# A change to a kernel

A Trainium2 kernel in raw Bass. Each change is traced through the code before it is run; then its result is given, and at the end why.

## The inputs

From the reference program:

~~~python
D_MODEL = 1024
BATCH = 1
SEQ = 512
DEPTH = 2
DEC_BATCH = 8
DEC_SEQ = 4
PAST_LEN = 512
PAGE_SIZE = 128
N_A_LAYERS = DEPTH // 2
N_B_LAYERS = DEPTH - N_A_LAYERS
D_FF = -(-8 * D_MODEL // (3 * 256)) * 256
CHUNK = 128
D_A = 2 * D_MODEL
A_GROUPS = 8
HEAD_DIM = 64
N_HEADS = D_MODEL // HEAD_DIM
N_KV_HEADS = 4
Q_PER_KV = N_HEADS // N_KV_HEADS
ROPE_DIM = HEAD_DIM // 4
ROPE_THETA = 500000.0
CMP_STRIDE = 16
CMP_LEN = 2 * CMP_STRIDE
SEL_BLOCK = 64
SEL_TOPK = 16
WINDOW = 512
Q_BLOCK = 128
N_BRANCH = 3
EPS = 1e-6
ATTN_SCALE = HEAD_DIM ** -0.5
kernel_name = 'yoco_gmlp_nsa_decode_step'
~~~

The reference program's inputs, by name, type and shape:

~~~text
x_prompt: float32 [1, 512, 1024]
x_sample: float32 [8, 4, 1024]
cache_kv_cmp: float32 [40, 128, 2, 4, 64]
cache_kv_slc: float32 [40, 128, 2, 4, 64]
state_kv_win: float32 [8, 512, 2, 4, 64]
page_table: int32 [8, 4]
norm_mix: float32 [2, 1024]
norm_ffn: float32 [2, 1024]
ffn_w_gate: float32 [2, 1024, 2816]
ffn_w_up: float32 [2, 1024, 2816]
ffn_w_down: float32 [2, 2816, 1024]
a_w_in: float32 [1, 1024, 4096]
a_ln_g: float32 [1, 2048]
a_ln_b: float32 [1, 2048]
a_w_spatial: float32 [1, 8, 128, 128]
a_b_spatial: float32 [1, 8, 128]
a_w_out: float32 [1, 2048, 1024]
kv_norm: float32 [1024]
kv_w: float32 [1024, 1536]
k_norm_cmp: float32 [64]
k_norm_slc: float32 [64]
k_norm_win: float32 [64]
cmp_pos_k: float32 [32, 64]
cmp_pos_v: float32 [32, 64]
cmp_w_k: float32 [32, 64, 64]
cmp_w_v: float32 [32, 64, 64]
b_w_in: float32 [1, 1024, 1072]
b_q_norm: float32 [1, 64]
b_w_out: float32 [1, 1024, 1024]
~~~

## The kernel

This version passes the check below. Parts that the changes do not touch are left out, as marked.

~~~python
import numpy as np
from collections import namedtuple
from contextlib import ExitStack
import concourse.bass as bass
from concourse import mybir
F32 = mybir.dt.float32
F32R = mybir.dt.float32r
I32 = mybir.dt.int32
ALU = mybir.AluOpType
ACT = mybir.ActivationFunctionType
AX = mybir.AxisListType
P = 128
D = 1024
KT = D // P
TP, NB, TS = 512, 8, 4
TD = NB * TS
T = TP + TD
HALF = T // 2
TT = TP // P + 1
# ... lines 20 to 23 left out
NH, NG, R, HD = 16, 4, 4, 64
# ... lines 25 to 28 left out
SUB, NCMP = 16, 31
# ... lines 30 to 35 left out
QT = TP // P
# ... lines 37 to 42 left out
A_HT = A_WL + 2 * KT * CW * 4
# ... lines 44 to 49 left out
C_ID, C_ONE, C_KEPT = 0, 128, 256
# ... lines 51 to 58 left out
def shape_constants():
# ... lines 60 to 85 left out
    half = HD // 8
    inv = (np.float32(500000.0) ** (-np.arange(half, dtype=np.float32) / np.float32(half))).astype(np.float32)
# ... lines 88 to 105 left out
        self.turn, self.at = i * per, self.n + per
# ... lines 107 to 113 left out
        self.unit = 0
        self.use = 0
        self.up = 0
    def take(self, items, units, up=0):
        at = (self.item, self.unit, self.use, self.up)
# ... lines 119 to 123 left out
def build_program(nc, x_prompt, x_sample, cache_kv_cmp, cache_kv_slc, state_kv_win, page_table,
# ... lines 125 to 129 left out
                  y_prompt, y_sample, kv_cmp_prompt, kv_cmp_sample, kv_slc_prompt, kv_slc_sample,
                  kv_win_prompt, kv_win_sample, a_v_sample):
    ctx = ExitStack()
    def at(name, addr, shape, dt=F32):
# ... lines 134 to 139 left out
    hT = at("hT", A_HT, [P, KT, T])
# ... lines 141 to 183 left out
    xtok = at("xtok", A_P1, [P, TT, D])
    few_v = at("few_v", A_P1 + 25856, [P, KT, TD])
    part_v = (at("part_vh", A_P1 + 26880, [P, 2, CW], F32R), at("part_vl", A_P1 + 28928, [P, 2, CW], F32R))
    few_k, few_q = (at(f"few_{n}", A_V + 34816 + 1024 * j, [P, KT, TD]) for j, n in enumerate("kq"))
# ... lines 188 to 199 left out
    qtok = at("qtok", A_P0, [P, TT, D])
# ... lines 201 to 210 left out
    crows = [at(f"crows{j}", a, [P, PAGES, 512]) for j, a in enumerate((A_RAW, A_RAW + 8192, A_WL, A_WL + 8192, A_WH + 8192))]
# ... lines 212 to 221 left out
    ecmp = [at(f"ecmp{j}", a, [P, NH, 32]) for j, a in enumerate((A_SG, A_SG + 2048, A_X + C_LATE * 4 + 1792, A_P1 + 32768))]
    kbd = kvtok[:, 3, 256:384].rearrange("p (a n) -> p a n", a=2)
    vcz = at("vcz", A_P0 + 16384, [P, NG, R, HD])
    PTs = [at(f"PTs{j}", a, [P, 2, PAST]) for j, a in enumerate((A_SG, A_P1 + 17408, A_P1 + 29696))]
# ... lines 226 to 228 left out
    PD = at("PD", A_P0, [P, 2 * (PAST + TD) + 32])
# ... lines 230 to 234 left out
    slots = [at(f"cache{j}", a, [P, 2, PAGES, 512])
             for j, a in enumerate((A_WH, A_WL, A_RAW, A_P2 + 30720, A_P2 + 8192, A_P2 + 30720 + 16384))]
    spare = at("spare", A_P0 + 11264, [P, PAGES, 512])
    sg2 = at("sg2", A_P2 + 17408, [P, 2, T])
    ytok = at("ytok", A_P2, [P, TT, D])
# ... lines 240 to 247 left out
    PS = ctx.enter_context(nc.psum_tensor("PS", [P, 8, 512], F32))
    ident = cst[:, C_ID:C_ID + P]
# ... lines 250 to 259 left out
    free = [sem("psum_slot0_free"), sem("psum_slot1_free")]
# ... lines 261 to 275 left out
    s_out = sem("outputs_stored")
# ... lines 277 to 307 left out
    y_tr, y_evd, y_eva = sem("y_transposed"), sem("y_stored_dve"), sem("y_stored_act")
# ... lines 309 to 312 left out
    PARTS = [4, 4, 4, 4, 6]
    FIRST = [sum(PARTS[:c]) for c in range(len(PARTS))]
    LAST = len(PARTS) - 1
    FFN_ORDER = [("up", 0)] + [x for c in range(LAST) for x in (("up", c + 1), ("down", c))] + [("down", LAST)]
    def take_ffn():
        got = {}
        for kind, c in FFN_ORDER:
            got[kind, c] = plan.take(PARTS[c], PARTS[c], up=PARTS[c]) if kind == "up" else plan.take(4, 4)
# ... lines 321 to 327 left out
    Item = namedtuple("Item", "n kind c j rs unit use up kn m after_seven")
    def ffn_items(l):
        found, m = [], 16 * l
        for kind, c in FFN_ORDER:
            item, unit, use, up = at_ffn[l][kind, c]
            for j in range(PARTS[c] if kind == "up" else 4):
                seven = kind == "up" and (c >= 2 or c == 1 and j >= 2)
                found.append(Item(item + j, kind, c, j, j % 2, unit + j, use + j // 2, up,
                                  KT if kind == "up" else PARTS[c], m if seven else None,
# ... lines 337 to 344 left out
    def ffn_pair(c):
        return (f1, f2)[c % 2]
# ... lines 347 to 415 left out
    OUTS = 16 * (NB + 1 + 5 + NB)
    def pair_of(c):
        return (act1, act2)[c % 2]
    def psum_u(ps, mt):
        return PS[:, 4 * ps + 2 * mt:4 * ps + 2 * mt + 2, 0:HALF]
# ... lines 421 to 424 left out
    def _(sp):
        def load_item(rs, n, src_lo, src_hi, kn=KT):
            sp.wait_ge(w_ready, n + 1)
            h = kn // 2
            sp.dma_start(raw[:, rs, 0:h, :], src_lo).then_inc(loaded[rs], 32)
            sp.dma_start(raw[:, rs, h:kn, :], src_hi).then_inc(loaded[rs], 32)
        def block_of(w, r0, kn, c):
            h = kn // 2 * P
            v = w[r0:r0 + kn * P, bass.ds(c, CW)]
# ... lines 434 to 439 left out
        def segment(at, w, turns, c0=0, r0=0, kn=KT, w_b=None):
            item = at[0]
            with sp.Fori(0, turns) as i:
                for s in range(2):
                    if w_b is None:
                        c = sp.snap(c0 + (2 * i + s) * CW)
                        src = block_of(w, r0, kn, c)
                    else:
                        c = sp.snap(c0 + i * CW)
                        src = block_of((w, w_b)[s], r0, kn, c)
                    n = sp.snap(item + 2 * i + s)
                    load_item(s, n, *src, kn=kn)
        def ffn(l):
            for kind, c in FFN_ORDER:
                if kind == "up":
                    segment(at_ffn[l][kind, c], ffn_w_gate[l], PARTS[c] // 2, c0=FIRST[c] * P, w_b=ffn_w_up[l])
                else:
                    segment(at_ffn[l][kind, c], ffn_w_down[l], 2, r0=FIRST[c] * P, kn=PARTS[c])
# ... lines 458 to 464 left out
        for j, g in enumerate((a_ln_g, a_ln_b)):
# ... lines 466 to 475 left out
        for b in range(NB):
            sp.dma_start(kv_win_sample[b, 0:PAST - TS], state_kv_win[b, TS:PAST]).then_inc(s_out, 16)
        segment(at_mix[1], a_w_in[0], 2, c0=D)
        sp.wait_ge(v_fin, 4 * TT)
        sp.dma_start(a_v_sample[0].rearrange("b t d -> (b t) d"), vt[0:TD, QT, :]).then_inc(s_out, 16)
        for c in range(2):
            segment(at_mixd[c], a_w_out[0], 2, r0=c * D)
        sp.wait_ge(up_done, at_mix[1][3] + 8)
        sp.dma_start(late[:, :], c_late).then_inc(s_late, 16)
        for j, g in enumerate((b_q_norm[0], k_norm_slc, k_norm_win)):
# ... lines 486 to 492 left out
        sp.dma_start(gw[:, :, :], b_w_in[0][:, D:D + 3 * NH].rearrange("(k p) n -> p k n", p=P)).then_inc(s_gw, 16)
        for j, w in enumerate((cmp_pos_k, cmp_pos_v)):
# ... lines 495 to 499 left out
        for dst, dst_s, br in ((kv_cmp_prompt, kv_cmp_sample, 0), (kv_slc_prompt, kv_slc_sample, 1),
                               (kv_win_prompt, None, 2)):
            sp.dma_start(dst[0].rearrange("(t p) a g d -> p t (a g d)", p=P),
                         kvtok[:, 0:QT, 512 * br:512 * br + 512]).then_inc(s_out, 16)
            if dst_s is not None:
                sp.dma_start(dst_s.rearrange("b t a g d -> (b t) (a g d)"),
                             kvtok[0:TD, QT, 512 * br:512 * br + 512]).then_inc(s_out, 16)
        for b in range(NB):
            sp.dma_start(kv_win_sample[b, PAST - TS:PAST].rearrange("t a g d -> t (a g d)"),
                         kvtok[TS * b:TS * b + TS, QT, 1024:1536]).then_inc(s_out, 16)
# ... lines 510 to 525 left out
        for j, w in enumerate((cmp_w_k, cmp_w_v)):
# ... lines 527 to 542 left out
        sp.wait_ge(s_out, OUTS)
# ... lines 544 to 555 left out
        for n in range(4):
            sp.wait_ge(w_ready, at_wo[0] + n + 1)
            if n == 2:
                sp.wait_ge(o_first, 1)
            v = b_w_out[0][:, n * CW:n * CW + CW].rearrange("(p g r d) n -> p g d r n", p=2, g=2, r=R)
            for g2 in range(2):
# ... lines 562 to 582 stand in the diff
                    for h in range(2):
                        mm = pe.matmul(PS[:, 4 * ps + 2 * mt + h, 0:HALF], W[:, rs, k, mt * P:mt * P + P],
                                       Xp[:, k * T + h * HALF:k * T + h * HALF + HALF],
                                       start=(k == 0 and W is wh and Xp is xh), stop=(k == kn - 1 and last))
                if k == kn - 1:
                    mm.then_inc(halves, 1)
            pe.wait_ge(w_ready, n + 3)
            if fresh is None:
                for mt in range(2):
# ... lines 592 to 597 stand in the diff
                pe.wait_ge(free[ps], 2 * use + 2)
                for k in range(kn):
                    pe.wait_ge(xn_ready, fresh + k + 1)
                    for mt in range(2):
                        products(mt, k)
                    if mid is not None and k == KT // 2:
                        mid()
        def item_b(rs, ps, n, use, X, kn=KT, fresh=None, mid=None, gated=False, alone=False):
            (xh, xl), few, part, f0, at_, use0, sel = X
            def products(t, k):
                a = k * T + t * P
                for Xp, W in ((xh, wh), (xh, wl), (xl, wh)):
                    mm = pe.matmul(PS[:, 4 * ps + t // 2, t % 2 * CW:t % 2 * CW + CW], Xp[:, a:a + P], W[:, rs, k, :],
                                   start=(k == 0 and W is wh and Xp is xh), stop=(k == KT - 1 and Xp is xl))
                return mm
            def partials(r=rs):
# ... lines 614 to 618 left out
            def gather():
# ... lines 620 to 622 left out
                pe.matmul(PS[0:TD, 4 * ps + 3, 0:CW], sel[:, :], part[0][:, rs, :], start=True, stop=False)
                return pe.matmul(PS[0:TD, 4 * ps + 3, 0:CW], sel[:, :], part[1][:, rs, :], start=False, stop=True)
            pe.wait_ge(w_ready, n + 3)
            if fresh == 0:
                pe.wait_ge(free[ps], 2 * use + 2)
# ... lines 628 to 637 left out
            elif fresh is None:
                if rs == 0:
# ... lines 640 to 644 left out
                pe.wait_ge(free[ps], 2 * use + 1)
                for t in range(QT):
                    for k in range(KT):
                        mm = products(t, k)
                    if t == QT - 2:
                        pe.wait_ge(free[ps], 2 * use + 2)
                        gather()
            else:
                pe.wait_ge(free[ps], 2 * use + 2)
                for k in range(KT):
                    pe.wait_ge(xn_ready, fresh + min(k + 2, KT))
                    for t in range(0, QT, 2):
                        products(t, k)
                if mid is not None:
                    mid()
# ... lines 660 to 666 left out
        def segment(item, at, turns, X, kn=KT, fresh=None, mid=None):
            done = 0
            if fresh is not None:
                item(0, 0, at[0], at[2], X, kn, fresh, mid)
                if mid is not None:
                    pe.wait_ge(*mid.read)
                if item is item_b:
                    item_b(1, 1, at[0] + 1, at[2], X, alone=True)
                else:
                    item(1, 1, at[0] + 1, at[2], X, kn)
                done = 1
            with pe.Fori(0, turns - done) as i:
                for s in range(2):
                    item(s, s, at[0] + 2 * (i + done) + s, at[2] + done + i, X, kn)
        def sum_squares(j, use):
            def mid():
                pe.wait_ge(acc_ready, KT * j)
                pe.wait_ge(free[1], 2 * use + 2)
                acc = sg[:, :, :].rearrange("p o t -> p (o t)")
                for t in range(TT):
                    m = P if t < QT else TD
                    mm = pe.matmul(PS[0:m, 6, t:t + 1], acc[:, t * P:t * P + m], ones[:, 0:1], start=True, stop=True)
                mm.then_inc(sum_done, 1)
            mid.read = (ms_ready, 4)
            return mid
        def spread_squares(j, use):
            def mid():
                pe.wait_ge(acc_ready, KT * j)
                pe.wait_ge(free[1], 2 * use + 2)
                for h in range(2):
                    mm = pe.matmul(PS[:, 4 + h, 0:HALF], ones, sg[:, 0, h * HALF:h * HALF + HALF], start=True, stop=True)
                mm.then_inc(r_sum, 1)
            mid.read = (r_ms, (j + 1) // 2)
            return mid
# ... lines 701 to 704 left out
        for n in range(2 * TT):
            t, half = n // 2, n % 2
            pe.wait_ge(s_x[t], 16)
            m = P if t < QT else TD
            if n == 2:
                pe.wait_ge(s_gain, 16 * 3)
                pe.wait_ge(st_set, 2)
                pe.transpose(PS[:, 3, 0:40], gtok[:, :], ident[0:40, 0:40]).then_inc(g_set, 1)
            if n >= 4:
                pe.wait_ge((x_evd, x_eva)[n % 2], (n - 4) // 2 + 1)
            for j in range(4):
                tr = pe.transpose(PS[:, 4 + n % 4, j * P:j * P + m], xtok[0:m, t, (4 * half + j) * P:(4 * half + j + 1) * P],
                                  ident[0:m, 0:m])
            tr.then_inc(x_tr, 1)
        pe.wait_ge(g_set, 2)
        segment(item_b, at_v, 4, (act0, few_v, part_v, 0, at_v[0], at_v[2], sel_v), fresh=0)
        def spread_and_turn():
# ... lines 722 to 727 left out
            for n in range(2):
                for j in range(4):
                    tr = pe.transpose(PS[:, 4 + n, j * P:j * P + P], wsraw[:, 4 * n + j, :], ident)
                tr.then_inc(x_tr, 1)
# ... lines 732 to 738 left out
        def mix_in(c, q, mid=None):
            item_a(q % 2, 0, at_mix[c][0] + q, at_mix[c][2] + q, act0, mid=mid)
# ... lines 741 to 757 left out
        mix_in(0, 0, mid=spread_and_turn)
# ... lines 759 to 763 left out
        mix_in(0, 1, mid=first_spatial)
# ... lines 765 to 769 left out
        for c in range(2):
            pe.wait_ge(up_done, at_mix[c][3] + 8)
            segment(item_a, at_mixd[c], 2, pair_of(c))
        def turn_out(t, k):
            if t < QT:
                return pe.transpose(PS[:, t, k % 4 * P:k % 4 * P + P], hT[:, k, t * P:t * P + P], ident)
            return pe.transpose(PS[0:TD, 4 + k // 4, k % 4 * P:k % 4 * P + P], hT[:, k, TP:T], ident)
        last_use = at_ffn[1]["down", LAST][2] + 1
        def turn_first_half():
            pe.wait_ge(free[0], 2 * last_use + 4)
            for t in range(QT):
# ... lines 781 to 786 stand in the diff
                for k in range(4):
                    for w, X, last in ((W[0][:, j, k, :], opH, False), (W[0][:, j, k, :], opL, False), (W[1][:, j, k, :], opH, True)):
                        mm = pe.matmul(PS[:, bank, 0:HALF], w, X[:, x, k, :],
                                       start=(k == 0 and not last and X is opH), stop=(k == 3 and last))
                return mm
            A, B = (wA, lA), (wB, lB)
# ... lines 793 to 796 left out
            else:
                pe.wait_ge(free[it.rs], 2 * it.use + 2)
# ... lines 799 to 806 left out
            if not it.after_seven:
                pe.wait_ge(free[1 - it.rs], 2 * it.use + 2 + 2 * it.rs)
            product(A, 3, 4, 4).then_inc(v_mm, 1)
            if it.after_seven:
                pe.wait_ge(free[1 - it.rs], 2 * it.use + 2 + 2 * it.rs)
            product(B, 2, 2, 5).then_inc(halves, 1)
            product(B, 0, 6, 6).then_inc(halves, 1)
        def ffn(l):
            for kind, c in FFN_ORDER:
                at = at_ffn[l][kind, c]
                if kind == "up" and c == 0:
                    segment(item_a, at, PARTS[c] // 2, act0, fresh=KT * (1, 4)[l], mid=spread_squares((1, 3)[l], at[2]))
                elif kind == "up":
                    for it in ffn_items(l):
                        if (it.kind, it.c) == (kind, c):
                            if it.m is None:
                                item_a(it.rs, it.rs, it.n, it.use, act0)
                            else:
                                item_seven(it)
                else:
                    pe.wait_ge(up_done, at_ffn[l]["up", c][3] + PARTS[c])
                    if c < LAST:
                        pe.wait_ge(v_jn, 2 * sevens_before(l, c + 2))
# ... lines 830 to 836 stand in the diff
        pe.wait_ge(f_sel, 6)
        segment(item_b, at_kv, 3, (act0, few_k, part_b, 8, at_kv[0], at_kv[2], sel_b), fresh=2 * KT, mid=sum_squares(2, at_kv[2]))
        pe.wait_ge(xn_ready, 4 * KT)
        pe.wait_ge(f_ready, 3)
        for q in range(NG):
            item_b(q % 2, q % 2, at_q[0] + q, at_q[2] + q // 2, (act1, few_q, part_b, 14, at_q[0], at_q[2], sel_b), gated=(q == 3))
# ... lines 843 to 861 left out
        for br in range(2):
            for p in range(2):
                bank = t_bank(n)
                c0 = 512 * (1 + br) + P * p
                for t in range(QT):
                    tr = pe.transpose(PS[:, bank, t * P:t * P + P], kvtok[:, t, c0:c0 + P], ident)
                tr.then_inc(t_done, 1)
                n += 1
        bank = t_bank(n)
        for br in range(2):
            for p in range(2):
                c0 = 512 * (1 + br) + P * p
                tr = pe.transpose(PS[:, bank, (2 * br + p) * TD:(2 * br + p + 1) * TD], kvtok[0:TD, QT, c0:c0 + P],
                                  ident[0:TD, 0:TD])
        tr.then_inc(t_done, 1)
        for t in range(TT):
            m = P if t < QT else TD
            tr = pe.transpose(PS[0:m, 7, t * 48:t * 48 + 48], gT[:, t * P:t * P + m], ident[0:3 * NH, 0:3 * NH])
        tr.then_inc(gate_tr, 1)
        def turn_queries(t, p, bank):
            m = P if t < QT else TD
            for r in range(R):
                tr = pe.transpose(PS[:, bank, r * P:r * P + m], qtok[0:m, t, (R * p + r) * P:(R * p + r + 1) * P],
                                  ident[0:m, 0:m])
            tr.then_inc(t_done, 1)
# ... lines 887 to 891 left out
        for p in range(2):
            for pg in range(PAGES):
                tr = pe.transpose(PS[:, p, pg * P:pg * P + P], kvtok[:, pg, P * p:P * p + P], ident)
        tr.then_inc(c_tr, 1)
# ... lines 896 to 902 left out
        for j in range(2):
            tr = pe.transpose(PS[:, 7, j * SUB:j * SUB + SUB], posr[:, j, :], ident[0:SUB, 0:SUB])
        tr.then_inc(c_ss, 1)
# ... lines 906 to 915 left out
        def cmp_turn(y, i):
# ... lines 917 to 923 left out
            for p in range(2):
                for pg in range(PAGES):
                    c0 = 256 * y + P * p
                    rows = kvtok[:, pg, c0:c0 + P] if y < 2 else crows[b % len(crows)][:, pg, 256 * (y % 2) + P * p:256 * (y % 2) + P * p + P]
                    tr = pe.transpose(PS[:, 2 * (m % 2) + p, pg * P:pg * P + P], rows, ident)
            tr.then_inc(c_tr, 1)
# ... lines 930 to 940 left out
        def values_turn(y, k):
# ... lines 942 to 944 left out
            for i in range(2 * k, 2 * min(k + 2, CHUNK_N[c])):
                tr = pe.transpose(PS[0:NCMP, vc_bank(c, k), P * (i - 2 * k):P * (i - 2 * k) + P],
                                  vcr[:, NCMP * i:NCMP * i + NCMP], ident)
            tr.then_inc(vc_tr, 1)
# ... lines 949 to 992 left out
        def block_turn():
            for j in range(QT):
# ... lines 995 to 997 left out
                for g in range(NG):
                    tr = pe.transpose(PS[:, 4 + j, g * P:g * P + P],
                                      ecmp[j][:, R * g:R * g + R, :].rearrange("p r n -> p (r n)"), ident)
                tr.then_inc(b_pt, 1)
# ... lines 1002 to 1020 left out
        def turn_probs(v):
# ... lines 1022 to 1024 left out
            for g2 in range(2):
# ... lines 1026 to 1031 left out
                for kt in range(qt + 1):
                    tr = pe.transpose(PS[:, 5 + n % 3, c0 + kt * P:c0 + kt * P + P],
                                      probs_at(v, g2)[:, kt * P:kt * P + P], ident)
                if u < WIDE or (g2 == 1 and (u < LAST_TILE or br == 1)):
                    tr.then_inc(a_pt, 1)
# ... lines 1037 to 1054 left out
        def d_keys(b, lo=0, hi=2):
# ... lines 1056 to 1058 left out
            for br in range(lo, hi):
                C = cached(b, br)
                for p in range(2):
                    if b >= 1:
                        pe.wait_ge((d_kd, d_ka)[p], 2 * (b - 1) + br + 1)
                    for pg in range(PAGES):
                        tr = pe.transpose(PS[:, 2 * br + p, pg * P:pg * P + P], C[:, pg, P * p:P * p + P], ident)
                    tr.then_inc(d_tr, 1)
# ... lines 1067 to 1092 left out
        def d_scores(bp):
            four = [(2 * bp + s, p, slice(64 * s + 32 * p, 64 * s + 32 * p + 32), slice(32 * p, 32 * p + 32))
# ... lines 1095 to 1110 left out
        def d_turn(bp):
            for copied_keys in (d_kd, d_ka):
                pe.wait_ge(copied_keys, min(4 * bp + 8, 2 * NB))
            for br in range(2):
                pe.wait_ge(d_ex, 5 * bp + br + 1)
                for pg in range(PAGES):
                    c0 = br * (PAST + TD) + pg * P
                    tr = pe.transpose(PS[:, br, pg * P:pg * P + P], PD[:, c0:c0 + P], ident)
                tr.then_inc(d_pt, 1)
            pe.wait_ge(d_ex, 5 * bp + 5)
            for br in range(2):
                c0 = br * (PAST + TD) + PAST
                pe.transpose(PS[0:TD, 2, br * P:br * P + P], PD[:, c0:c0 + TD], ident)
            c0 = 2 * (PAST + TD)
            pe.transpose(PS[0:NCMP, 2, 2 * P:3 * P], PD[:, c0:c0 + NCMP], ident).then_inc(d_pt, 1)
        def d_weigh(bp):
            if bp >= 1:
                pe.wait_ge(d_oh, 4 * bp)
            four = [(s, [cached(2 * bp + s, br) for br in range(2)], slice(64 * s + 32 * p, 64 * s + 32 * p + 32), P * p)
# ... lines 1130 to 1146 left out
        def d_back(bp):
            pe.wait_ge(d_oe, bp + 1)
            pe.transpose(PS[:, 7, 3 * P:4 * P], od[:, 0:P], ident).then_inc(d_ot, 1)
# ... lines 1150 to 1181 left out
            d_back(bp)
            if 2 * bp + 4 < NB:
                d_keys(2 * bp + 5)
        out_first(1)
        out_rest()
        pe.wait_ge(o_lo, 2 * KT)
# ... lines 1188 to 1205 stand in the diff
            return KTb[:, n // 2, n % 2, :], PS[:, bank, :]
        if n == 4:
            return knT[:, :, :, :].rearrange("p b g t -> p (b g t)"), PS[:, bank, 0:4 * TD]
        kind, n = divmod(n - TK, TQ)
        t, p = (n // 2, n % 2) if kind else (n % TT, n // TT)
# ... lines 1211 to 1215 left out
    def x_bank(n):
        t, half = n // 2, n % 2
        m = P if t < QT else TD
        return (hT[:, 4 * half:4 * half + 4, t * P:t * P + m],
                PS[:, 4 + n % 4, :].rearrange("p (k t) -> p k t", k=4)[:, :, 0:m])
    NORM_OUT = [[(0, act0)], [(16, act0)], [(32, act0), (8, act1)], [(24, act0)]]
    NORM_AT = [0, 8, 16, 32]
    def head_out(x, p, g2, bp):
        v = x[64 * g2:64 * g2 + 64, R * p:R * p + R, TP + 2 * TS * bp:TP + 2 * TS * (bp + 1)]
        return v.rearrange("q r (s t) -> q s r t", s=2)
# ... lines 1226 to 1234 stand in the diff
    @block.scalar
    def _(act):
        def split(rs, n, turn, unit=None, half=None, kn=KT):
            act.wait_ge(loaded[rs], 64 * (turn + 1))
            if unit is not None:
                act.wait_ge(halves, 2 * unit + 2)
            elif half is not None:
                act.wait_ge(halves, half)
            act.activation(wh[:, rs, 0:kn, :], raw[:, rs, 0:kn, :], ACT.Copy).then_inc(w_hi, 1)
        def segment(at, turns, evac, tail=True):
            item, unit, use, up = at
            def body(i, splits):
                for s in range(2):
                    evac(i, s, unit + 2 * i + s, use + i)
                    if splits:
                        split(s, item + 2 * i + s + 2, item // 2 + 1 + i, unit + 2 * i + s)
            with act.Fori(0, turns if tail else turns - 1) as i:
                body(i, True)
            if not tail:
                body(turns - 1, False)
        def partials(part, s, f):
            act.wait_ge(f_mm, f + 1)
            act.activation(part[0][:, s, :], PS[:, 4 * s + 2, 0:CW], ACT.Copy).then_inc(f_hi, 1)
# ... lines 1258 to 1281 left out
        def query_evac(i, s, unit, use):
            q = qtok[:, :, :].rearrange("p t (x r g d) -> p t x r g d", x=2, r=R, g=2)
            act.wait_ge(halves, 2 * unit + 1)
            for t in range(QT):
                ins = act.activation(q[:, t, i, :, s, :], PS[:, 4 * s + t // 2, t % 2 * CW:t % 2 * CW + CW]
                                     .rearrange("p (r d) -> p r d", r=R), ACT.Copy, scale=stats[:, C_RS + t:C_RS + t + 1])
            ins.then_inc(free[s], 1)
            act.wait_ge(halves, 2 * unit + 2)
            act.activation(q[:, QT, i, :, s, :], PS[:, 4 * s + 3, 0:CW].rearrange("p (r d) -> p r d", r=R),
                           ACT.Copy, scale=stats[:, C_RS + QT:C_RS + TT]).then_inc(free[s], 1)
        def none(i, s, unit, use):
            pass
        def high(X, g, k):
            act.activation(X[0][:, k * T:(k + 1) * T], hT[:, k, :], ACT.Copy, scale=gains[:, g + k:g + k + 1]).then_inc(xh_ready, 1)
        def last_segment(at, j):
            item, unit, use, up = at
            g, X = NORM_OUT[j][0]
            for m in range(4):
                i, s = m // 2, m % 2
                for mt in range(2):
                    act.wait_ge(free[s], 2 * (use + i) + mt + 3)
                    high(X, g, 2 * m + mt)
                    act.activation(xs[:, 2 * m + mt, :], hT[:, 2 * m + mt, :], ACT.Square).then_inc(sq_ready, 1)
# ... lines 1305 to 1321 left out
        def first_high(k, g):
            h = hT[:, k, 2 * P * g:(2 * P, T)[g]]
            act.activation(first(act0[0], k, g), h, ACT.Copy, scale=gains[:, k:k + 1]).then_inc((e_high, xh_ready)[g], 1)
        for t in range(TT):
            act.wait_ge(x_tr, 2 * t + 2)
            dst, src = x_bank(2 * t + 1)
            act.activation(dst, src, ACT.Copy).then_inc(x_eva, 1)
# ... lines 1329 to 1342 left out
        for t in range(TT):
            m = P if t < QT else TD
            act.activation(flat[0:m, t * D:(t + 1) * D], xtok[0:m, t, :], ACT.Square,
# ... lines 1346 to 1359 left out
        for c in range(2):
            item, unit, use, up = at_mix[c]
            for q in range(4):
# ... lines 1363 to 1368 left out
                split(q % 2, item + q + 2, (item + q) // 2 + 1, half=mix_half(c, q, 0, 1))
        segment(at_mixd[0], 2, none)
# ... lines 1371 to 1378 left out
        def operands_high(l, k):
            act.wait_ge(x_made, 4 * l + k + 1)
            act.activation(opH[:, 0, k, :], made[k % 2][:, 0, :], ACT.Copy)
            act.activation(opH[:, 1:7, k, :], made[k % 2][:, 2:8, :], ACT.Copy).then_inc(x_high, 1)
        def blocks_high(it, before):
            act.wait_ge(loaded[it.rs], 64 * (it.n // 2 + 1))
            act.wait_ge(halves, 2 * before.unit + 2)
            act.activation(whA[it.rs][:, 0:2, :, :].rearrange("p c k n -> p (c k) n"), raw[:, it.rs, :, 0:P],
                           ACT.Copy).then_inc(v_hi, 1)
        def first_sums_high(it):
            act.wait_ge(v_sum, 4 * it.m + 2)
            act.activation(whA[it.rs][:, 2:4, :, :], weight_sums(it)[0][:, :, :, :], ACT.Copy).then_inc(v_hi, 1)
        def other_sums_high(it):
            act.wait_ge(x_done, 4 * (it.m // 16 + 1))
            act.activation(whB[it.rs][:, 0, :, :], raw[:, it.rs, 4:KT, P:CW], ACT.Copy).then_inc(v_hi, 1)
            act.wait_ge(v_sum, 4 * it.m + 4)
            act.activation(whB[it.rs][:, 1:3, :, :], weight_sums(it)[1][:, :, :, :], ACT.Copy).then_inc(w_hi, 1)
        def first_out(it):
# ... lines 1397 to 1402 left out
            act.activation((sg if gate else ug)[:, 1, HALF:T], PS[:, 0, 0:HALF], ACT.Copy).then_inc(v_cp, 1)
        def products_high(it):
            X = ffn_pair(it.c)
            a = 2 * (it.j // 2) * T
            act.wait_ge(v_up, it.m + 1)
            act.activation(X[0][:, a:a + 2 * T], ug[:, :, :].rearrange("p m t -> p (m t)"), ACT.Copy).then_inc(v_uh, 1)
        def ffn(l):
            items = ffn_items(l)
            for e, it in enumerate(items[:-4]):
# ... lines 1412 to 1416 left out
                if ahead.m is None:
                    split(ahead.rs, ahead.n, ahead.n // 2, it.unit, kn=ahead.kn)
# ... lines 1419 to 1436 left out
            else:
                segment(at, 2, none, tail=False)
        spread_deviations(1)
        ffn(0)
        g, X = NORM_OUT[2][1]
# ... lines 1442 to 1445 left out
        segment_few(at_kv, 3, rows_evac(kvtok, ACT.Copy), part_b, 8, True)
# ... lines 1447 to 1454 left out
        def take(n):
            act.wait_ge(t_done, n + 1)
            dst, src = turned(n)
            act.activation(dst, src, ACT.Copy).then_inc(t_eva, 1)
        for q in range(NG):
# ... lines 1460 to 1465 left out
            if q == 0:
                act.wait_ge(s_gw, 16)
                act.activation(gwh[:, :, :], gw[:, :, :], ACT.Copy).then_inc(gw_hi, 1)
# ... lines 1469 to 1478 left out
            if q == 2:
                act.wait_ge(gate_mm, 1)
                for h in range(2):
                    act.activation(gT[:, h * HALF:h * HALF + HALF], PS[0:3 * NH, (2, 7)[h], 0:HALF], ACT.Copy).then_inc(gate_st, 1)
# ... lines 1483 to 1490 left out
        def cmp_rows(y, i):
# ... lines 1492 to 1494 left out
            for g2 in range(2 if groups_of(y)[i] in WHOLE else 1):
                for u in range(2):
                    dst, src = rows_of(y, i, g2, u)
                    act.activation(dst, src, ACT.Copy).then_inc(c_eva, 1)
        def cmp_second(y):
# ... lines 1500 to 1503 left out
            act.activation(later[y % 2][:, 0:n], PS[64:P, 4 + y % 2, 0:n], ACT.Copy).then_inc(c_bt, 1)
# ... lines 1505 to 1515 left out
        def values_out(y, k):
# ... lines 1517 to 1519 left out
            act.activation(vc[:, CHUNK_AT[c] + k:CHUNK_AT[c] + k + w, :].rearrange("n s e -> n (s e)"),
                           PS[0:NCMP, vc_bank(c, k), 0:256 * w], ACT.Copy).then_inc(vc_done, 1)
# ... lines 1522 to 1528 left out
        act.wait_ge(s_out, OUTS)
# ... lines 1530 to 1544 left out
        def fill():
            act.wait_ge(z_set, QT + 1)
            for r in range(R):
                act.activation(vcz[32 * r:32 * r + NCMP, :, r, :], vc[:, 0, :].rearrange("n (g d) -> n g d", g=NG),
                               ACT.Copy).then_inc(z_fill, 1)
        def sample_queries(j):
# ... lines 1551 to 1553 left out
            src = q[64 * g2:64 * g2 + 64, R * p:R * p + R, TP:T].rearrange("q r (b t) -> q b r t", b=NB)
            act.activation(dst, src, ACT.Copy).then_inc(q_bd, 1)
# ... lines 1556 to 1574 left out
        def heads_out(u):
            qt, p, r = pair(u)
            act.wait_ge(a_o, 2 * u + 2)
            act.activation(oT[:, R * p + r, qt * P:qt * P + P], PS[:, 4, 0:P], ACT.Copy).then_inc(a_oh, 1)
        def narrow_turned(u):
            act.wait_ge(a_pt, turn_number(2 * u, 0) + 1)
            act.wait_ge(a_o, max(WSTEPS, 2 * u - 4))
            act.activation(PTs[u % 3][:, 0, :], PS[:, 5 + turn_number(2 * u, 0) % 3, :], ACT.Copy).then_inc(a_pta, 1)
        def probs_turned(v):
# ... lines 1584 to 1588 left out
            act.activation(PTs[v % 3][:, 0, 0:W], PS[:, 5 + 2 * v % 3, 0:W], ACT.Copy).then_inc(a_pta, 1)
        def d_keys(b, lo=0, hi=2):
            if b == 1:
                act.wait_ge(s_out, OUTS)
            for br in range(lo, hi):
                act.wait_ge(d_tr, 4 * b + 2 * br + 2)
                act.activation(KTd[b % 2][:, br, 1, :], PS[:, 2 * br + 1, :], ACT.Copy).then_inc(d_ka, 1)
        for u in range(PAIRS + 3):
# ... lines 1597 to 1601 left out
            if u == 0:
                act.wait_ge(s_out, OUTS)
                for j in range(QT):
                    act.wait_ge(b_pt, j + 1)
                    act.activation(PTc[:, QT - 1 - j, :], PS[:, 4 + j, :], ACT.Copy).then_inc(b_pe, 1)
# ... lines 1607 to 1629 left out
        def d_exps(bp):
            act.wait_ge(d_mx, bp + 1)
            W = PAST + TD
            for j, (c0, n, src, row) in enumerate(((0, PAST, PS[:, 4, :], 1), (W, PAST, PS[:, 5, :], 2),
# ... lines 1634 to 1641 left out
        for bp in range(NB // 2):
            act.wait_ge(d_pt, 3 * bp + 2)
            act.activation(PTd[:, 4:8, :].rearrange("p k t -> p (k t)"), PS[:, 1, :], ACT.Copy).then_inc(d_pta, 1)
# ... lines 1645 to 1651 left out
            for p in range(2):
                for g2 in range(2):
                    act.activation(head_out(oT, p, g2, bp), head_psum(p, g2), ACT.Copy).then_inc(d_oh, 1)
# ... lines 1655 to 1657 left out
        for h in (1, 0):
            for k in range(KT):
                a = k * T + h * HALF
                act.activation(act2[0][:, a:a + HALF], oT[:, k, h * HALF:h * HALF + HALF], ACT.Copy).then_inc(o_hi, 1)
        split(1, at_wo[0] + 1, at_wo[0] // 2)
        root_table()
# ... lines 1664 to 1673 stand in the diff
        def split(rs, n, kn=KT):
            dve.wait_ge(w_hi, n + 1)
            dve.tensor_tensor(wl[:, rs, 0:kn, :], raw[:, rs, 0:kn, :], wh[:, rs, 0:kn, :].bitcast(F32),
                              ALU.subtract).then_inc(w_ready, 1)
        def segment(at, turns, evac, tail=True, steps=0):
            item, unit, use, up = at
            def body(i, splits):
                for s in range(2):
                    evac(i, s, unit + 2 * i + s, use + i)
                    if splits:
                        split(s, item + 2 * i + s + 2)
            n = turns if tail else turns - 1
            with dve.Fori(0, n) as i:
                link.loop(i, steps)
                body(i, True)
            link.done(n, steps)
            if not tail:
                body(turns - 1, False)
# ... lines 1692 to 1705 left out
                body(i, False)
            body(turns - 1, not ahead)
        def stats_evac(i, s, unit, use):
            dve.wait_ge(free[s], 2 * use + 4)
            for t in range(TT):
# ... lines 1711 to 1722 stand in the diff
            dve.tensor_tensor(X[1][:, c], u[:, mt, :], X[0][:, c].bitcast(F32), ALU.subtract).then_inc(up_done, 1)
        def gated(at, X):
            def evac(i, s, unit, use):
                if s == 0:
                    for mt in range(2):
# ... lines 1728 to 1748 left out
        def low(X, g, k, n):
            dve.wait_ge(xh_ready, n + 1)
            x = slice(k * T, (k + 1) * T)
            dve.scalar_tensor_tensor(out=X[1][:, x], in0=hT[:, k, :], scalar=gains[:, g + k:g + k + 1],
                                     in1=X[0][:, x].bitcast(F32), op0=ALU.mult, op1=ALU.subtract).then_inc(xn_ready, 1)
        def last_segment(at, j):
# ... lines 1755 to 1757 left out
            for m in range(4):
                i, s = m // 2, m % 2
                residual(i, s, unit + m, use + i)
# ... lines 1761 to 1768 left out
        def token_squares(j):
# ... lines 1770 to 1773 left out
            for a, b, m in ((0, QT, P), (QT, TT, TD)):
                dst = stats[0:m, C_MS + a:C_MS + b]
                dve.tensor_scalar(dst, PS[0:m, 6, a:b] if j else dst, 1.0 / D, EPS, ALU.mult, ALU.add).then_inc(ms_ready, 1)
# ... lines 1777 to 1779 left out
        def spread_squares(j):
            dve.wait_ge(r_sum, j + 1)
            dve.tensor_scalar(halved(rsb[:, :]), PS[:, 4:6, 0:HALF], 1.0 / D, EPS, ALU.mult, ALU.add).then_inc(r_ms, 1)
# ... lines 1783 to 1785 left out
        def selector(sel, n):
            own = sel[:, :].bitcast(F32)
            dve.tensor_tensor(sel[:, :], ident[:, 0:TD], ident[:, TD:2 * TD], ALU.add).then_inc(f_sel, 1)
            for j in range(2, 4):
                dve.wait_ge(f_sel, n + j - 1)
                dve.tensor_tensor(sel[:, :], own, ident[:, TD * j:TD * j + TD], ALU.add).then_inc(f_sel, 1)
        for j, s in enumerate((free[0], free[0], free[1], free[1], w_ready, w_ready)):
# ... lines 1793 to 1797 left out
        def first_low(k, g):
            dve.wait_ge((e_high, xh_ready)[g], k + 1)
            dve.scalar_tensor_tensor(out=first(act0[1], k, g), in0=hT[:, k, 2 * P * g:(2 * P, T)[g]], scalar=gains[:, k:k + 1],
# ... lines 1801 to 1825 left out
        for t in range(TT):
            w = P if t < QT else TD
            dve.tensor_scalar(sg[:, 0, t * P:t * P + w], ident[:, 0:w], stats[:, C_RS + t:C_RS + t + 1], None, ALU.mult).then_inc(d_ready, 1)
# ... lines 1829 to 1849 left out
        def mix_multiply(c, q):
            item, unit, use, up = at_mix[c]
            u = mix_gate(c, q)
            for mt in range(2):
                dve.wait_ge(halves, mix_half(c, q, 1, mt))
                dve.wait_ge(g_act, up + 2 * q + mt + 1)
                link(dve.tensor_tensor(u[:, mt, 0:TP], u[:, mt, 0:TP], PS[:, 4 + 2 * mt, :], ALU.mult))
                dve.tensor_tensor(u[:, mt, TP:T], u[:, mt, TP:T], PS[:, 5 + 2 * mt, 0:TD],
# ... lines 1858 to 1860 left out
        def finish(c, mid=None):
# ... lines 1862 to 1866 left out
            if mid is not None:
                mid()
# ... lines 1869 to 1876 left out
        finish(0, mid=lambda: mix_scale(0, 0, 1))
# ... lines 1878 to 1881 left out
        dve.tensor_tensor(pick[:, :], ident[:, 0:GA], ident[:, 32:32 + GA], ALU.add).then_inc(s_br, 1)
# ... lines 1883 to 1893 left out
        finish(1, mid=lambda: mix_scale(0, 1, 1))
# ... lines 1895 to 1904 left out
        segment(at_mixd[0], 2, residual)
        last_segment(at_mixd[1], 1)
        def operands_made(l, k):
            x, g = made[k % 2], NORM_OUT[(1, 3)[l]][0][0]
            for half in range(2):
                tile = k + 4 * half
                link.put(dve.scalar_tensor_tensor(out=x[:, 2 * half:2 * half + 2, :].rearrange("p h t -> p (h t)"),
                                                  in0=hT[:, tile, :], scalar=gains[:, g + tile:g + tile + 1], in1=rsb[:, :],
# ... lines 1913 to 1922 left out
        def sums(it):
            first, other = weight_sums(it)
            lo, hi, own = raw[:, it.rs, 0:4, :], raw[:, it.rs, 4:KT, :], 4 * it.m
            dve.wait_ge(loaded[it.rs], 64 * (it.n // 2 + 1))
# ... lines 1927 to 1933 left out
        def blocks_low(it):
            dve.wait_ge(v_hi, 3 * it.m + 1)
            dve.tensor_tensor(wlA[it.rs][:, 0:2, :, :].rearrange("p c k n -> p (c k) n"), raw[:, it.rs, :, 0:P],
                              whA[it.rs][:, 0:2, :, :].rearrange("p c k n -> p (c k) n").bitcast(F32), ALU.subtract)
        def sums_low(it):
            first, other = weight_sums(it)
            dve.wait_ge(v_hi, 3 * it.m + 2)
            dve.tensor_tensor(wlA[it.rs][:, 2:4, :, :], first[:, :, :, :], whA[it.rs][:, 2:4, :, :].bitcast(F32), ALU.subtract)
            dve.wait_ge(v_hi, 3 * it.m + 3)
            dve.tensor_tensor(wlB[it.rs][:, 0, :, :], raw[:, it.rs, 4:KT, P:CW], whB[it.rs][:, 0, :, :].bitcast(F32), ALU.subtract)
            dve.wait_ge(w_hi, it.n + 1)
            dve.tensor_tensor(wlB[it.rs][:, 1:3, :, :], other[:, :, :, :], whB[it.rs][:, 1:3, :, :].bitcast(F32),
# ... lines 1946 to 1960 left out
        def join_last(it):
# ... lines 1962 to 1965 left out
            dve.tensor_tensor(flat, PS[:, 5:7, 0:HALF], flat, ALU.add).then_inc(free[it.rs], 2)
# ... lines 1967 to 1970 left out
        def products_low(it):
            X = ffn_pair(it.c)
# ... lines 1973 to 1976 left out
        def ffn(l):
            items = ffn_items(l)
            for e, it in enumerate(items[:-4]):
# ... lines 1980 to 1984 left out
                elif it.kind == "up":
                    gated(at_ffn[l]["up", it.c], ffn_pair(it.c))(it.j // 2, it.rs, it.unit, it.use)
                else:
                    residual(it.j // 2, it.rs, it.unit, it.use)
# ... lines 1989 to 1992 left out
                if ahead.m is None:
                    split(ahead.rs, ahead.n, ahead.kn)
# ... lines 1995 to 2005 left out
                    join_second(items[e + 1])
                if e < 4:
                    operands_made(l, e)
            at = at_ffn[l]["down", LAST]
            if l == 0:
# ... lines 2011 to 2017 stand in the diff
        for k in range(KT):
            low(X, g, k, NORM_AT[2] + KT + k)
        token_squares(1)
        segment_few(at_kv, 3, none, part_b, 8, True)
        def heads(x, cols_, gain):
# ... lines 2023 to 2035 left out
        def rope_products(x, H, t, at_):
            x1, x2, cos, sin, tmp = rope_parts(x, H, t, at_)
            for j, (a, b) in enumerate(((x1, cos), (x2, sin), (x2, cos), (x1, sin))):
# ... lines 2039 to 2130 left out
        def cmp_rows(y):
            for i, m in enumerate(groups_of(y)):
# ... lines 2133 to 2184 left out
        dve.wait_ge(s_out, OUTS)
# ... lines 2186 to 2244 left out
        def d_keys(b, lo=0, hi=2):
            if b == 1:
                dve.wait_ge(s_out, OUTS)
# ... lines 2248 to 2274 left out
        def d_maxima(bp, mid=None):
# ... lines 2276 to 2282 left out
            if mid is not None:
                d_keys(mid, 0, 1)
# ... lines 2285 to 2301 left out
        d_maxima(0, mid=2)
# ... lines 2303 to 2321 left out
            for k in range(KT):
                a = k * T + h * HALF
                dve.wait_ge(o_hi, (1 - h) * KT + k + 1)
                dve.tensor_tensor(act2[1][:, a:a + HALF], oT[:, k, h * HALF:h * HALF + HALF],
                                  act2[0][:, a:a + HALF].bitcast(F32), ALU.subtract).then_inc(o_lo, 1)
        split(1, at_wo[0] + 1)
# ... lines 2328 to 2336 stand in the diff
        def few_tokens(few, g):
            pool.tensor_tensor(few[:, :, :], hT[:, :, TP:T], gains[:, g:g + KT].unsqueeze(2).to_broadcast([P, KT, TD]),
                               ALU.mult).then_inc(f_ready, 1)
        pool.wait_ge(xn_ready, KT)
        few_tokens(few_v, 0)
        pool.wait_ge(xn_ready, 3 * KT)
# ... lines 2343 to 2351 left out
        for p in range(2):
            for g2 in range(2):
                rows = slice(64 * g2, 64 * g2 + 64)
# ... lines 2355 to 2383 left out
OUTPUTS = [("y_prompt", (1, TP, D)), ("y_sample", (NB, TS, D)),
           ("kv_cmp_prompt", (1, TP, 2, NG, HD)), ("kv_cmp_sample", (NB, TS, 2, NG, HD)),
           ("kv_slc_prompt", (1, TP, 2, NG, HD)), ("kv_slc_sample", (NB, TS, 2, NG, HD)),
           ("kv_win_prompt", (1, TP, 2, NG, HD)), ("kv_win_sample", (NB, PAST, 2, NG, HD)),
# ... lines 2388 to 2403 left out
~~~

## The check

Each version is built for the chip and then run in the instruction-level simulator with its race detector on. The run must end, and the outputs must be finite and agree with the reference within bounds. A version can fail by a data race, a semaphore race, a deadlock, NaN or inf, wrong values, a read of memory that it has not written, or a refusal by the build. The simulator fills memory that was never written with NaN and refuses most reads of bytes that still belong to an earlier tile.

## Change 1, to the kernel above

~~~diff
--- before.py
+++ after.py
@@ -562,21 +562,25 @@
                 for p in range(2):
                     sp.dma_start(raw[64 * g2:64 * g2 + 64, n % 2, R * p:R * p + R, :], v[p, g2]).then_inc(loaded[n % 2], 16)
         ffn(1)
-        for half in range(2):
-            for t in range(QT):
-                if half == 0:
-                    sp.wait_ge(y_eva, t + 1)
-                else:
-                    sp.wait_ge(*((y_evd, t // 2 + 1), (y_eva, QT + t // 2 + 1))[t % 2])
-                c = slice(512 * half, 512 * half + 512)
-                sp.dma_start(y_prompt[0, t * P:(t + 1) * P, c], ytok[:, t, c]).then_inc(s_out, 16)
+        y_rows = y_sample.rearrange("b t d -> (b t) d")
+        for t in range(QT):
+            sp.wait_ge(y_eva, t + 1)
+            sp.dma_start(y_prompt[0, t * P:(t + 1) * P, 0:512], ytok[:, t, 0:512]).then_inc(s_out, 16)
+        for j in range(2):
+            for t in (j, 2 + j):
+                sp.wait_ge(*((y_eva, QT + t + 1), (y_evd, t - 1))[t // 2])
+                sp.dma_start(y_prompt[0, t * P:(t + 1) * P, 512:D - P], ytok[:, t, 512:D - P]).then_inc(s_out, 16)
+        sp.wait_ge(y_eva, QT + 3)
+        sp.dma_start(y_rows[:, 0:D - P], ytok[0:TD, QT, 0:D - P]).then_inc(s_out, 16)
         sp.wait_ge(y_evd, 3)
-        sp.wait_ge(y_eva, QT + 3)
-        sp.dma_start(y_sample.rearrange("b t d -> (b t) d"), ytok[0:TD, QT, :]).then_inc(s_out, 16)
-        sp.wait_ge(s_out, OUTS + (2 * QT + 1) * 16)
+        sp.wait_ge(y_eva, QT + 4)
+        sp.dma_start(y_prompt[0, :, D - P:D].rearrange("(t p) d -> p t d", p=P), ytok[:, 0:QT, D - P:D]).then_inc(s_out, 16)
+        sp.wait_ge(y_evd, 4)
+        sp.dma_start(y_rows[:, D - P:D], ytok[0:TD, QT, D - P:D]).then_inc(s_out, 16)
+        sp.wait_ge(s_out, OUTS + (2 * QT + 3) * 16)
     @block.tensor
     def _(pe):
-        def item_a(rs, ps, n, use, X, kn=KT, fresh=None, mid=None):
+        def item_a(rs, ps, n, use, X, kn=KT, fresh=None, mid=None, late_mid=None):
             xh, xl = X
             def products(mt, k):
                 for W, Xp, last in ((wh, xh, False), (wh, xl, False), (wl, xh, True)):
@@ -592,6 +596,8 @@
                     pe.wait_ge(free[ps], 2 * use + mt + 1)
                     for k in range(kn):
                         products(mt, k)
+                        if mt == 1 and k == kn // 2 and late_mid is not None:
+                            late_mid()
                     if mt == 0 and mid is not None:
                         mid()
             else:
@@ -781,6 +787,16 @@
                 for k in range(4):
                     tr = turn_out(t, k)
                 tr.then_inc(y_tr, 1)
+        def turn_second_half():
+            pe.wait_ge(free[1], 2 * last_use + 3)
+            for t in range(QT):
+                pe.wait_ge(y_eva, t + 1)
+                for k in range(4, KT - 1):
+                    tr = turn_out(t, k)
+                tr.then_inc(y_tr, 1)
+            for k in range(KT - 1):
+                tr = turn_out(QT, k)
+            tr.then_inc(y_tr, 1)
         def item_seven(it):
             wA, lA, wB, lB = whA[it.rs], wlA[it.rs], whB[it.rs], wlB[it.rs]
             def product(W, j, x, bank):
@@ -830,7 +846,8 @@
                     if l == 1 and c == LAST:
                         segment(item_a, at, 1, ffn_pair(c), PARTS[c])
                         for s in range(2):
-                            item_a(s, s, at[0] + 2 + s, at[2] + 1, ffn_pair(c), PARTS[c], mid=(None, turn_first_half)[s])
+                            item_a(s, s, at[0] + 2 + s, at[2] + 1, ffn_pair(c), PARTS[c], mid=(None, turn_first_half)[s],
+                                   late_mid=(None, turn_second_half)[s])
                     else:
                         segment(item_a, at, 2, ffn_pair(c), PARTS[c])
         ffn(0)
@@ -1188,18 +1205,11 @@
         item_a(1, 1, at_wo[0] + 1, at_wo[2], act2)
         segment(item_a, (at_wo[0] + 2, 0, at_wo[2] + 1), 1, act2)
         ffn(1)
-        for t in range(QT):
-            pe.wait_ge(y_eva, t + 1)
-            if t == 0:
-                pe.wait_ge(free[1], 2 * last_use + 3)
-            for k in range(4, KT - 1):
-                turn_out(t, k)
         pe.wait_ge(free[1], 2 * last_use + 4)
         for t in range(QT):
-            turn_out(t, KT - 1).then_inc(y_tr, 1)
-        for k in range(KT):
-            tr = turn_out(QT, k)
+            tr = pe.transpose(PS[:, 6, t * P:t * P + P], hT[:, KT - 1, t * P:t * P + P], ident)
         tr.then_inc(y_tr, 1)
+        pe.transpose(PS[0:TD, 7, 0:P], hT[:, KT - 1, TP:T], ident).then_inc(y_tr, 1)
     def turned(n):
         bank = TURN_BANK[n] if n < TK + TQ else 6
         if n < 4:
@@ -1226,9 +1236,16 @@
     def head_psum(p, g2):
         v = PS[64 * g2:64 * g2 + 64, 7, 3 * P:4 * P].rearrange("q (s x) -> q s x", s=2)
         return v[:, :, 32 * p + 16 * g2:32 * p + 16 * g2 + 16].rearrange("q s (r t) -> q s r t", r=R)
-    def y_piece(t, half):
-        m, c = (P if t < QT else TD), slice(512 * half, 512 * half + 512)
-        return ytok[0:m, t, c], PS[0:m, t if t < QT else 4 + half, :]
+    def y_first(t):
+        return ytok[:, t, 0:512], PS[:, t, :]
+    def y_second(t):
+        if t < QT:
+            return ytok[:, t, 512:D - P], PS[:, t, 0:3 * P]
+        return ytok[0:TD, QT, 0:D - P], PS[0:TD, 4:6, :].rearrange("p b n -> p (b n)")[:, 0:D - P]
+    def y_last(t):
+        if t < QT:
+            return ytok[:, t:t + 2, D - P:D], PS[:, 6, t * P:t * P + 2 * P].rearrange("p (t n) -> p t n", t=2)
+        return ytok[0:TD, QT, D - P:D], PS[0:TD, 7, 0:P]
     def query(q):
         v = qtok[:, :, :].rearrange("p t (x r g d) -> p t x r g d", x=2, r=R, g=2)
         return v[:, :, q // 2, :, q % 2, :]
@@ -1664,10 +1681,14 @@
         last_segment(at_wo, 3)
         spread_deviations(2)
         ffn(1)
-        for half, pieces in enumerate((range(QT), (1, 3, QT))):
-            for t in pieces:
-                act.wait_ge(y_tr, QT * half + t + 1)
-                act.activation(*y_piece(t, half), ACT.Copy).then_inc(y_eva, 1)
+        for t in range(QT):
+            act.wait_ge(y_tr, t + 1)
+            act.activation(*y_first(t), ACT.Copy).then_inc(y_eva, 1)
+        for t in (0, 1, QT):
+            act.wait_ge(y_tr, QT + t + 1)
+            act.activation(*y_second(t), ACT.Copy).then_inc(y_eva, 1)
+        act.wait_ge(y_tr, 2 * QT + 2)
+        act.activation(*y_last(0), ACT.Copy).then_inc(y_eva, 1)
     @block.vector
     def _(dve):
         link = Link(dve, dstep)
@@ -1711,12 +1732,18 @@
                 dve.bn_stats(bstat[:, t, bass.ds(2 * i + s, 1), :], vt[:, t, bass.ds((2 * i + s) * CW, CW)]).then_inc(v_stat, 1)
         def none(i, s, unit, use):
             pass
-        def residual(i, s, unit, use):
+        def residual(i, s, unit, use, mid=None):
             for mt in range(2):
+                if mt == 1 and mid is not None:
+                    mid()
                 dve.wait_ge(halves, 2 * unit + mt + 1)
                 h = hT[:, bass.ds(2 * (2 * i + s) + mt, 1), :].rearrange("p o (h t) -> p (o h) t", h=2)
                 dve.tensor_tensor(h, psum_u(s, mt), h, ALU.add).then_inc(free[s], 1)
                 dve.wait_ge(free[s], 2 * use + mt + 3)
+        def second_pieces():
+            for t in (2, 3):
+                dve.wait_ge(y_tr, QT + t + 1)
+                dve.tensor_copy(*y_second(t)).then_inc(y_evd, 1)
         def store(X, tile, mt, u=sg):
             c = bass.ds(tile * T, T)
             link(dve.tensor_copy(X[0][:, c], u[:, mt, :]))
@@ -2011,7 +2038,9 @@
                 selector(sel_b, 3)
                 last_segment(at, 2)
             else:
-                segment(at, 2, residual, tail=False)
+                segment(at, 1, residual)
+                residual(1, 0, at[1] + 2, at[2] + 1)
+                residual(1, 1, at[1] + 3, at[2] + 1, mid=second_pieces)
         spread_squares(1)
         ffn(0)
         g, X = NORM_OUT[2][1]
@@ -2328,9 +2357,10 @@
         last_segment(at_wo, 3)
         spread_squares(2)
         ffn(1)
-        for t, half in ((0, 1), (2, 1), (QT, 0)):
-            dve.wait_ge(y_tr, QT + t + 1)
-            dve.tensor_copy(*y_piece(t, half)).then_inc(y_evd, 1)
+        dve.wait_ge(y_tr, 2 * QT + 2)
+        dve.tensor_copy(*y_last(2)).then_inc(y_evd, 1)
+        dve.wait_ge(y_tr, 2 * QT + 3)
+        dve.tensor_copy(*y_last(QT)).then_inc(y_evd, 1)
     @block.gpsimd
     def _(pool):
         pool.memset(vt[:, QT, :], 0.0)
~~~

### Trace

1. Hunks in order.
- SP tail: new `y_rows`, 4 + 4 + 1 + 1 + 1 stores, waits on `y_eva`/`y_evd`, final `s_out` count.
- PE `item_a`: `late_mid` hook inside mt == 1.
- New `turn_second_half`: banks 0-3 again, banks 4-5 for the sample rows, `y_tr`.
- `ffn` passes `late_mid` for s = 1.
- PE tail: tile 7 turned into bank 6 (four token tiles) and bank 7 (sample rows).
- `y_piece` becomes `y_first`, `y_second`, `y_last`.
- ACT tail: four first pieces, pieces 0, 1, QT, then `y_last(0)`.
- DVE: `residual` gains `mid`; `second_pieces`; the segment is unrolled by hand; the tail has `y_last(2)` and `y_last(QT)`.

2. `y_tr` on PE: `turn_first_half` gives 1..4. `turn_second_half` gives 5..8 for t = 0..3 and 9 for the sample rows. The tail gives 10 (bank 6) and 11 (bank 7). Consumers: ACT waits 1..4, then 5, 6, 9, then `2 * QT + 2` = 10. DVE waits 7 and 8, then 10 and 11. Each value names its producer, and all increments come from one engine whose matmuls complete in order.

3. Stores. `y_eva`: 1..4 first pieces, 5 (t=0), 6 (t=1), 7 (QT), 8 (`y_last(0)`). `y_evd`: 1 (t=2), 2 (t=3), 3 (`y_last(2)`), 4 (`y_last(QT)`). SP's `((y_eva, QT + t + 1), (y_evd, t - 1))[t // 2]` gives 5, then evd 1, then 6, then evd 2. The sample store waits 7. The last-column store waits evd 3 and eva 8, which cover both pairs of token tiles. The last store waits evd 4. The count is 4 + 4 + 1 + 1 + 1 = 11, and `2*QT + 3` = 11.

4. Is a deadlock possible in the new interleaving? In the last item (s = 1, kn = 6) PE does mt = 0 into banks 4-5, then `mid`, then mt = 1 into banks 6-7. After k = 3 it enters `turn_second_half` and waits `free[1] >= 2*last_use+3`. DVE raises that at the end of its mt = 0, before `mid()`, because the hook runs at the start of mt == 1. DVE then waits for `y_tr` 7 and 8. PE needs only `y_eva` 1..4 for those, and ACT raises them from `y_tr` 1..4, already issued. ACT's printed work before them is `ffn(1)`, whose last segment evacuates nothing. PE afterwards finishes k = 4, 5, raises `halves`, and DVE's mt = 1 proceeds. There is no cycle.

5. Does `turn_second_half` read finished hT? It reads tiles 4..6, and tiles 0..6 for the sample rows. Tiles 0-3 come from items 0-1, and tiles 4-5 are covered by `free[0] >= 2*last_use+4` in `turn_first_half`. Tile 6 is mt = 0 of the last item, covered by +3. Tile 7 is read only in the tail, after `free[1] >= 2*last_use+4`.

6. Banks during the late turn. Bank t is rewritten only after `y_eva >= t + 1`, so ACT has left it. Banks 4-5 were read by DVE before +3. The open accumulation groups are in banks 6-7; a `first_mm` clear reaches only the written bank, so partial sums survive. ACT reads bank 0 while PE writes bank 1, and DVE reads bank 2 while PE writes bank 3: distinct banks.

7. The hand-unrolled residual. `segment(at, 1, residual)` runs one loop trip with both splits, as `tail=False` with two turns did. The units at[1]+2 and at[1]+3 with use at[2]+1 equal `unit + 2*i + s` and `use + i` for i = 1. The tile indices 4..7 match `2 * (2 * i + s) + mt`.

8. Shapes. `y_second(QT)` flattens banks 4:6 and takes 896 columns: k = 0..3 in bank 4, k = 4..6 in bank 5 columns 0..383, exactly what was turned. `y_second(t)` reads 384 columns into 512:896. `y_last(t)` is [128, 2, 128] on both sides. The DRAM view `"(t p) d -> p t d"` matches `ytok[:, 0:QT, 896:1024]`. All are fp32; ACT and DVE may read PSUM.

9. Is ytok free early? The sample row occupies A_P2 + 16384 to 20480, overlapping `sg2` at A_P2 + 17408, and is now written while the last products still run. Those products read only `ffn_pair(4)`, which is f1; its address is left out. First pieces were already written at this stage in ytok rows 0-3. Nothing printed shows a clash.

10. The tail's bank 6. PE writes t = 0..3 at columns 0, 128, 256, 384 of bank 6, all 128 partitions, and raises `y_tr` to 10. ACT: `act.wait_ge(y_tr, 2 * QT + 2)` then a copy from `PS[:, 6, 0:256]`. DVE: `dve.wait_ge(y_tr, 2 * QT + 2)` then `tensor_copy` from `PS[:, 6, 256:512]`. What orders the two reads? Neither waits on the other's `y_eva` or `y_evd`. DVE has finished its residual (PE needed that to write bank 6), and ACT has only the sample piece from `y_tr` 9 before it, issued well earlier. Both start on the same increment.

11. Do disjoint columns or read-against-read excuse this? The Trainium skill's PSUM page says a ScalarE read and a VectorE read in one bank and quadrant collide, disjoint columns included, and readers get wrong data. Both reads span all four quadrants of bank 6. The replaced code gave each piece its own bank (`t`, or `4 + half`), so no two engines met there. The conflict stands.

12. Remaining place: PE writes bank 7 for the sample rows while bank 6 is read, another bank; `y_last(QT)` waits 11. This is clean.

13. Weighing. Counts, data order, shapes and progress all hold. The one fault is the unordered pair of ACT and DVE reads of PSUM bank 6 on `y_tr` 10, expected on nearly any schedule. What stays uncertain is whether the detector reports two reads of disjoint columns. The forecast is a PSUM bank conflict, reported as a data race; otherwise the version would pass.

Verdict before the run: it fails with a data race (chance of passing: 42 in 100).

### Result

The version failed with a data race.

~~~text
PsumBankConflict: PSUM bank conflict (core 0): Activation READ(PS) and the earlier DVE READ(PS) both use PSUM bank 6, partitions 0-31, and nothing orders them: the earlier instruction is DVE instruction #1566 and engine Activation is only synchronized with DVE instructions through #1565.
Prior Instruction I-18805 : DVE TensorCopy wait:S[y_transposed]>=10 out=[dt.float32@ytok_169_set+2944:[[5120, 128], [1024, 2], [1, 128]]] in=[dt.float32@PS_set+3328:[[4096, 128], [1, 256]]]  update:S[y_stored_dve]++1
Current Instruction I-15359 : ACT Activation wait:S[y_transposed]>=10 out=[dt.float32@ytok_169_set+896:[[5120, 128], [1024, 2], [1, 128]]] in=[dt.float32@PS_set+3072:[[4096, 128], [1, 256]], 0, 1, 0] func=ActivationFunctionType.Copy  update:S[y_stored_act]++1
~~~

## Trying a fix

Steps 10 and 11 found this: `PS_set+3072` and `PS_set+3328` are columns 0 and 256 of bank 6, read by ACT's `y_last(0)` and DVE's `y_last(2)` after `y_transposed` 10. Separate banks are needed; token tiles 2 and 3 can join the sample rows in bank 7, whose copies DVE makes.

~~~diff
--- before.py
+++ after.py
@@ -1208,7 +1208,8 @@
         pe.wait_ge(free[1], 2 * last_use + 4)
         for t in range(QT):
-            tr = pe.transpose(PS[:, 6, t * P:t * P + P], hT[:, KT - 1, t * P:t * P + P], ident)
-        tr.then_inc(y_tr, 1)
-        pe.transpose(PS[0:TD, 7, 0:P], hT[:, KT - 1, TP:T], ident).then_inc(y_tr, 1)
+            tr = pe.transpose(PS[:, 6 + t // 2, t % 2 * P:t % 2 * P + P], hT[:, KT - 1, t * P:t * P + P], ident)
+            if t == 1:
+                tr.then_inc(y_tr, 1)
+        pe.transpose(PS[0:TD, 7, 2 * P:3 * P], hT[:, KT - 1, TP:T], ident).then_inc(y_tr, 1)
     def turned(n):
         bank = TURN_BANK[n] if n < TK + TQ else 6
@@ -1245,6 +1246,6 @@
     def y_last(t):
         if t < QT:
-            return ytok[:, t:t + 2, D - P:D], PS[:, 6, t * P:t * P + 2 * P].rearrange("p (t n) -> p t n", t=2)
-        return ytok[0:TD, QT, D - P:D], PS[0:TD, 7, 0:P]
+            return ytok[:, t:t + 2, D - P:D], PS[:, 6 + t // 2, 0:2 * P].rearrange("p (t n) -> p t n", t=2)
+        return ytok[0:TD, QT, D - P:D], PS[0:TD, 7, 2 * P:3 * P]
     def query(q):
         v = qtok[:, :, :].rearrange("p t (x r g d) -> p t x r g d", x=2, r=R, g=2)
@@ -2358,7 +2359,6 @@
         spread_squares(2)
         ffn(1)
-        dve.wait_ge(y_tr, 2 * QT + 2)
+        dve.wait_ge(y_tr, 2 * QT + 3)
         dve.tensor_copy(*y_last(2)).then_inc(y_evd, 1)
-        dve.wait_ge(y_tr, 2 * QT + 3)
         dve.tensor_copy(*y_last(QT)).then_inc(y_evd, 1)
     @block.gpsimd
~~~

ACT alone reads bank 6 after `y_tr` 10. DVE alone reads bank 7, and only after `y_tr` 11, when all three transposes into it are done; PE writes bank 7 while ACT reads bank 6. `free[1]` already covers both banks, and the totals of `y_tr`, `y_evd`, `y_eva` and `s_out` stay the same. What remains is the final stores, which the failed run may not have reached, and the address clash of step 9; a pass is likely. Chance of passing: 88 in 100.

The patched version passed the check.

The run bears out the cause and the patch, which cures the fault: ACT's copy reads bank 6 and DVE's two copies read bank 7. It also completes the final stores with agreeing outputs, though no run was on a chip. "Separate banks are needed" was too strict: a wait that orders the two reads of bank 6 would remove the conflict as well. With the patch, `y_last(2)` now waits for the sample rows' transpose too, which DVE needs because PE writes that transpose into the same bank.

## Why change 1 failed

The deciding rule is in the message and on the Trainium skill's PSUM page: two engines on one bank and quadrant conflict, reads against reads and disjoint columns included. Before the change no bank of this output tail was open to two reading engines at once; ACT's first read of a bank came before PE's `pe.wait_ge(y_eva, t + 1)` and its refill.

On a chip the run would go wrong if the reads overlap: the page measures `PSUM_COLLISION` and mostly wrong data for colliding readers. This kernel on a chip was not run.

The trace in hindsight. Steps 10 and 11 decided it. A false statement stands in step 11: "The replaced code gave each piece its own bank". Its `y_piece` used bank `t` for both halves of a token tile, so each of banks 0-3 served two pieces, one after the other. The first run settles the doubt in step 13: the detector does report two reads of disjoint columns. Step 9's "read only `ffn_pair(4)`" is too narrow, since the products also read the weights `wh` and `wl`. That step rested on left-out addresses; the patched version's pass shows no clash in the simulator.

To carry over. When one PSUM bank's evacuation is split between ScalarE and VectorE, check that something orders the two reads, or that they use different banks or different 32-partition quadrants; disjoint columns and read-only access do not make them safe.
